# A change to a kernel

A Trainium2 kernel in raw Bass. Each change is traced through the code before it is run; then its result is given, and at the end why.

## The inputs

From the reference program:

~~~python
D_MODEL = 1024
BATCH = 1
SEQ = 1024
DEPTH = 1
HEAD_DIM = 64
ATTN_HEADS_PER_GROUP = 8
DILATED_GROUPS = ((128, 1), (512, 4), (2048, 16))
N_GROUPS = 3
ATTN_WIDTH = ATTN_HEADS_PER_GROUP * HEAD_DIM
N_ATTN_HEADS = N_GROUPS * ATTN_HEADS_PER_GROUP
QBLOCK = 128
N_BUCKETS = 32
MAX_DISTANCE = 2048
RWKV_HEADS = 8
RWKV_HEAD_SIZE = 64
RWKV_WIDTH = RWKV_HEADS * RWKV_HEAD_SIZE
DECAY_LORA = 64
AAA_LORA = 64
GN_EPS = 64e-5
RMS_EPS = 1e-6
QKV_COLS = 3 * N_GROUPS * ATTN_WIDTH
OFF_ATTN_GATE = QKV_COLS
OFF_RWKV = OFF_ATTN_GATE + ATTN_WIDTH
RWKV_SHIFT_COLS = 3 * RWKV_WIDTH + DECAY_LORA + AAA_LORA
OFF_RWKV_GATE = OFF_RWKV + RWKV_SHIFT_COLS
OFF_MERGE = OFF_RWKV_GATE + RWKV_WIDTH
IN_COLS = OFF_MERGE + 2 * D_MODEL
DEPTH_2 = 2
N_A_LAYERS = DEPTH_2 // 2
N_B_LAYERS = DEPTH_2 - N_A_LAYERS
CHUNK = 128
A_WIDTH = 2 * D_MODEL
A_GROUPS = 8
A_GROUP_CH = A_WIDTH // A_GROUPS
N_Q_HEADS = D_MODEL // HEAD_DIM
N_KV_HEADS = 4
Q_PER_KV = N_Q_HEADS // N_KV_HEADS
def setup_inputs(seed=0):
    out = dict(first_inputs(seed))
    for name, value in second_inputs(seed + 1).items():
        if name != "x":
            out[name + "_2"] = value
    return out
def setup_inputs(seed=0):
    import zlib
    import numpy as np
    out = dict(_drawn_inputs(seed))
    spreads = {}
    factors = {'rwkv_ln_b': 5.25, 'a_ln_g_2': 2.926, 'a_ln_b_2': 6.997}
    for name, (base, spread) in spreads.items():
        noise = np.random.default_rng([zlib.crc32(name.encode()), seed]).standard_normal(out[name].shape)
        drawn = base * np.exp(spread * noise) if base else spread * noise
        out[name] = __import__('jax').numpy.asarray(drawn.astype(out[name].dtype))
    for name, factor in factors.items():
        out[name] = (out[name] * factor).astype(out[name].dtype)
    return out
~~~

## The kernel

This version passes the check below. Parts that the changes do not touch are left out, as marked.

~~~python
from contextlib import ExitStack
import math
import numpy as np
import concourse.bass as bass
from concourse import mybir
F32 = mybir.dt.float32
F32R = mybir.dt.float32r
ALU = mybir.AluOpType
ACT = mybir.ActivationFunctionType
P = 128
T = 1024
D = 1024
HALF = 512
KT = D // P
PAIRS = 4
# ... lines 16 to 19 left out
NCH = T // C
# ... lines 21 to 27 left out
EPS = 1e-6
# ... lines 29 to 34 left out
    ident = np.eye(P)
    blocks = (r[:, None] // C == r[None, :] // C)
    ones = np.ones((P, P))
# ... lines 38 to 79 left out
def build(nc, d, out):
    ctx = ExitStack()
    with ctx:
        base = (nc.sbuf_base + 255) // 256 * 256
        def at(name, kb, shape, dt=F32):
            n = int(np.prod(shape[1:])) * 4
            assert kb * KB + n <= 207 * KB + 512, (name, kb, n)
            return nc.alloc_sbuf_tensor_at(name, list(shape), dt, offset=base + int(kb * KB))
        def sem(name):
            return ctx.enter_context(nc.semaphore(name))
        G = [nc.alloc_psum_tensor(f"gemm{h}", [P, HALF], F32) for h in range(2)]
        S2 = nc.alloc_psum_tensor("scores", [P, 2 * HALF], F32)
        PT2 = nc.alloc_psum_tensor("probs_t", [P, 2 * HALF], F32)
        PV = nc.alloc_psum_tensor("weighted", [P, HALF], F32)
        MB = nc.alloc_psum_tensor("max_rows", [P, HALF], F32)
# ... lines 95 to 100 left out
        ident = cst[:, 0:128]
        blocks = cst[:, 128:256]
        ones = cst[:, 256:384]
# ... lines 104 to 111 left out
        gain = {n: prm[:, 8 * i:8 * i + 8] for i, n in enumerate(
            ("pre_norm_gain", "post_norm_gain", "a_pre_g_2", "a_post_g_2", "kv_norm_g_2", "b_pre_g_2", "b_post_g_2"))}
# ... lines 114 to 173 left out
        xt2 = at("x_again", 128, [P, KT, T])
        nsq = at("norm_squares", 192, [P, T])
# ... lines 176 to 181 stand in the diff
        vg_first = [at(f"mlp_vg_first{b}", 178 + 8 * b, [P, HALF]) for b in range(2)]
        vln = at("mlp_v", 128, [P, 8, AW])
# ... lines 184 to 190 left out
        sg = at("mlp_s", 196, [P, T])
        vg = at("mlp_vg", 124, [P, T])
# ... lines 193 to 204 stand in the diff
        pr2 = at("prob2", 76, [P, 2, 4, 256])
        pts2 = at("prob2_t", 84, [P, 4, 256])
        scaled_s = at("scaled_product2", 92, [P, 2, HALF])
# ... lines 208 to 211 left out
        x3_stage, ident_r = at("x3_stage", 204, [P, HALF]), at("ident_r", 206, [P, P], F32R)
# ... lines 213 to 219 left out
        x2_d = nc.dram_tensor("x2_scratch", (P, KT, T), F32).ap()
# ... lines 221 to 223 left out
        def unit(name, w, rows, col, nk=KT):
# ... lines 225 to 251 left out
        U_O = len(units)
        for j in range(KT):
            unit("wo", d["w_out"][0], 0, j * P)
        U_V = len(units)
# ... lines 256 to 262 left out
        U_AO = len(units)
# ... lines 264 to 266 left out
        U_KV = len(units)
# ... lines 268 to 270 left out
        U_QZ = len(units)
# ... lines 272 to 274 left out
        U_BO = len(units)
        for ch in range(2):
# ... lines 277 to 289 left out
        LOW_AFTER = {U_QZ + 5: (0,), U_QZ + 7: (1,), U_QZ + 10: (2,), U_QZ + 12: (3,), U_QZ + 15: (4,), U_QZ + 16: (5,), U_QZ + 17: (6, 7)}
        O_FIRST, O_SECOND = (4, 5, 6, 7), (6, 7, 4, 5)
# ... lines 292 to 305 stand in the diff
                slot_before[u] = last_in[u % 2]
                last_in[u % 2] = u
# ... lines 308 to 313 left out
        SQ_BASE = 28
# ... lines 315 to 317 left out
        ADD_BASE = 21
        ADDS = KT - 2
        sq_add = {U_O + 3: [(SQ_OUT, None, 1)], U_O + 4: [(SQ_OUT, None, 2)], U_O + 6: [(SQ_OUT, None, 3)],
                  U_O + 7: [(SQ_OUT, 0, 4), (SQ_OUT, 0, 5), (SQ_OUT, 0, 6)], U_V: [(SQ_OUT, 1, 6)],
                  U_V + 1: [(SQ_X2, 0, 1), (SQ_OUT, 1, 7), (SQ_X2, 0, 2), (SQ_X2, 0, 3), (SQ_OUT, 1, 4), (SQ_X2, 0, 4), (SQ_X2, 0, 5), (SQ_X2, 0, 6)],
                  U_V + 3: [(SQ_X2, 1, k) for k in range(1, 7)]}
# ... lines 324 to 331 stand in the diff
            counts.update({"in": SIDE_IN, "norm": SIDE_NORM, "bonus": SIDE_BONUS if p else SIDE_BONUS + 4})
            counts.update({f"amat{f}": SIDE_AMAT[f] for f in range(4)})
# ... lines 334 to 336 left out
            first = sorted(range(3 * NCH), key=lambda i: (i % 3 == 0, i))
# ... lines 338 to 354 left out
        def bank_of(u, h):
            return run_no[u, h] % 2
# ... lines 357 to 361 left out
        den_slots = {20 * p + (28 if p < LAST else 26): p for p in range(PAIRS)}
        weight_slots = {20 * p + (29 if p < LAST else 26): p for p in range(PAIRS)}
# ... lines 364 to 369 stand in the diff
            first = n == 0 if g == 0 else (n % 2 == 0 if g == 1 else True)
            return (1,) if first else (0, 1)
# ... lines 372 to 391 left out
        def E(name):
# ... lines 393 to 399 stand in the diff
        g_evac = [E("gemm_evac0"), E("gemm_evac1")]
        bias_in = [E("bias_in0"), E("bias_in1")]
# ... lines 402 to 407 stand in the diff
            last = max(run_no[u, h] for h in range(2)) if u < U_BO else 2 * u + 1
            eng.wait_ge(g_full[last % 2], last // 2 + 1)
        def weight_part(u, low, ks):
            n = ks.stop - ks.start
            if u == U_END - 1:
# ... lines 413 to 418 stand in the diff
            else:
                c0 = 1024 + P * ks.start
                row = wx_v[:, 2 * w_extra[u] + low, c0:c0 + P * n]
            return row.rearrange("p (k c) -> p k c", c=P)
        def weight_tile(u, low, k):
            return weight_part(u, low, slice(k, k + 1))[:, 0, :]
        @block.sync
        def _(sp):
# ... lines 427 to 430 left out
            for u in range(2, U_END):
                name, src, nk = units[u]
                sp.wait_ge(E("w_split"), u - 1)
                dst = raw[:, u % 2, 0:nk, :]
                if u >= U_BO:
                    dst = raw[:, u % 2].rearrange("p k c -> p (k c)").rearrange("p (k n) -> p k n", k=2)
                sp.dma_start(dst, src).then_inc(w_raw[u % 2], 16)
# ... lines 438 to 447 left out
        def _(pool):
            Q = Own(pool, E("pool_chain"))
            def parts(n, size):
                return [slice(i, min(i + size, n)) for i in range(0, n, size)]
            for u in range(U_END):
                nk, s = units[u][2], u % 2
                pool.wait_ge(w_raw[s], 16 * (u // 2 + 1))
                if U_KV <= u < U_BO:
                    g = gain["kv_norm_g_2" if u < U_QZ else "b_pre_g_2"]
                    pool.wait_ge(E("prm_in"), 32)
                    for ks in parts(KT, 2):
                        Q(pool.tensor_tensor(raw[:, s, ks, :], raw[:, s, ks, :], g[:, ks].unsqueeze(2).to_broadcast([P, 2, P]), ALU.mult))
                if u in (U_O + 4, U_O + 5):
# ... lines 461 to 466 stand in the diff
                    Q(pool.tensor_copy(weight_part(u, 0, ks), raw[:, s, ks, :]))
                for ks in parts(nk, 2):
                    Q(pool.tensor_tensor(weight_part(u, 1, ks), raw[:, s, ks, :], weight_part(u, 0, ks).bitcast(F32), ALU.subtract), E("w_split") if ks.stop == nk else None)
                for i in LOW_AFTER.get(u, ()):
# ... lines 471 to 481 stand in the diff
                    for ts in parts(n, 256):
                        cs = slice(first + ts.start, first + ts.stop)
                        Q(pool.tensor_tensor(sq_buf[0][:, cs], sq_buf[0][:, cs], sq_buf[1][:, cs], ALU.add), E("sq_added") if ts.stop == n else None)
                for k in y2_add.get(u, ()):
                    pool.wait_ge(E("sq"), SQ_BASE + k + 1)
                    for ts in parts(T, 256):
                        Q(pool.tensor_tensor(sq_buf[0][:, ts], sq_buf[0][:, ts], sq_buf[1][:, ts], ALU.add), E("sq_added") if ts.stop == T else None)
                for p in range(PAIRS - 1):
                    i = u - 2 - (U_SIDE[p + 1] - 4)
                    if 0 <= i < 3:
                        for h in range(2):
                            pool.wait_ge(*emptied(u - 2, h))
# ... lines 494 to 496 left out
        def _(pe):
            def gemm_step(u, h, k, hi, lo, start=True, stop_=True):
                nk, b = units[u][2], bank_of(u, h)
                if k == 0:
# ... lines 501 to 512 stand in the diff
                for k in range(units[u][2]):
                    if ready:
                        ready(k, h)
                    gemm_step(u, h, k, hi, lo, start, stop_)
            def moving(hi, lo):
                return (lambda k, h: hi[:, k, HALF * h:HALF * h + HALF]), (lambda k, h: lo[:, k, HALF * h:HALF * h + HALF])
# ... lines 519 to 528 left out
            def v_rows(gi):
                u = 10 * (gi // 3) + 3 * (gi % 3) + 2
                for h in range(2):
                    pe.wait_ge(*emptied(u, h))
# ... lines 533 to 538 left out
            def scores(c):
                p, g, t = quads[c]
                gi = 3 * p + g
                for h in range(2):
                    pe.wait_ge(*emptied(10 * p + 3 * g + 1, h))
# ... lines 544 to 552 left out
            def transposes(c):
# ... lines 554 to 557 left out
                pe.wait_ge(E("v_rows"), 2 * (3 * p + g) + 2)
# ... lines 559 to 590 left out
            def spread_weight(p, b):
                th, g = b // 3, b % 3
                pe.wait_ge(E("w_low"), p + 1)
                if 6 * p + b > 0:
                    pe.wait_ge(E("blended"), 6 * p + b)
                pe.matmul(MB[:], pick[:, th * P:th * P + P], weight[p][:, g, :], start=True, stop=True).then_inc(E("w_spread"), 1)
# ... lines 597 to 773 left out
            for j in range(KT):
                for i, src in enumerate((OA, OR)):
# ... lines 776 to 804 stand in the diff
                    gemm_half(U_O + j, h, *MG, ready=(lambda k, h: pe.wait_ge(E("low_part"), PART["m"] + k + 1)) if j == 0 and h == 0 else None)
# ... lines 806 to 815 left out
            def h2_ready(k, h):
                pe.wait_ge(E("low_part"), PART["h2"] + KT * h + k + 1)
            def v_rows_of(g):
                pe.wait_ge(E("scaled_used"), 2 * g + 2)
                if 2 * g > 0:
                    pe.wait_ge(E("vln_rows"), 2 * g)
                for t in range(2):
                    src = vg_first[t][:] if g < 4 else vg[:, halves[t]]
# ... lines 824 to 868 left out
            def y_ready(k0):
                return lambda k, h: pe.wait_ge(E("low_part"), PART["y"] + k0 + k + 1)
            for j in range(KT):
                for kh in range(2):
                    u = U_AO + 2 * j + kh
# ... lines 874 to 905 stand in the diff
                for x, hh, ti in pairwise:
                    n = 2 * t + ti
# ... lines 908 to 912 left out
            def transposes2(c):
# ... lines 914 to 916 left out
                for x, hh, ti in quad:
                    for b in key_blocks2(2 * t + ti):
                        m = pe.transpose(PT2[:, x * 256 + b * P:x * 256 + b * P + P], pr2[:, c % 2, x, b * P:b * P + P], ident)
# ... lines 920 to 925 stand in the diff
                    n = 2 * t + ti
# ... lines 927 to 944 stand in the diff
                if 0 <= c - 2 < 4 * QP:
# ... lines 946 to 950 left out
                if s in x3_slot:
# ... lines 952 to 957 stand in the diff
                for kk in range(2):
                    k, ws = 2 * kp + kk, slice(4 * kk, 4 * kk + 4)
# ... lines 960 to 964 left out
                    first = m0 if kk == 0 else first
                return first, m
            def bank_free(n):
# ... lines 968 to 975 left out
                else:
                    pe.wait_ge(g_evac[n - 6], outs_at_end)
            for ch in range(2):
# ... lines 979 to 985 stand in the diff
                                bank_free(n)
                            else:
                                pe.wait_ge(E("bo_mul"), n + 1)
                        for kp in kps:
                            first, m = out_part(n, U_BO + 4 * ch + kp)
                        if ch == 1 and kps[0] == 0 and n == 0:
                            first.then_inc(w_used, 1)
# ... lines 993 to 997 left out
        def _(dve):
# ... lines 999 to 1029 left out
                    V(v.tensor_copy(vrows[:, gi % 2, 4 * t:4 * t + 4, :], PT2[:, HALF * t:HALF * t + HALF].rearrange("p (n c) -> p n c", n=4)), E("v_rows"))
# ... lines 1031 to 1065 left out
            def weight_low(p):
                dve.wait_ge(E("w_high"), p + 1)
                V(v.tensor_tensor(weight[p][64:98], rw_max[:], weight[p][0:34].bitcast(F32), ALU.subtract), E("w_low"))
# ... lines 1069 to 1078 left out
            def mixed_in(i):
                dst = (lora[:], *raw_of)[i]
                for h in range(2):
                    dve.wait_ge(*emptied(U_R + i, h))
# ... lines 1083 to 1134 left out
                V(v.tensor_tensor(olo[:, k, :], oF[:, k, :] if k >= 4 else oA[k][:], ohi[:, k, :].bitcast(F32), ALU.subtract), E("low_part"))
# ... lines 1136 to 1263 left out
            def merged_low(j):
                dve.wait_ge(E("high_part"), PART["m"] + j + 1)
                V(v.scalar_tensor_tensor(mlo[:, j, 0, :], gates[:, 2 * j + 1, :], 0.5, mhi[:, j, :].bitcast(F32), ALU.mult, ALU.subtract), E("low_part"))
            for j in range(KT):
                u = U_M + 2 * j
                dve.wait_ge(E(f"load_{j // 2}"), 32)
                for i in range(2):
                    for h in range(2):
                        cs = slice(HALF * h, HALF * h + HALF)
                        wait_full(dve, u + i, h)
                        V(v.scalar_tensor_tensor(gates[:, 2 * j + i, cs], gates[:, 2 * j + i, cs], 1.0, G[h][:], ALU.add, ALU.mult), emptied(u + i, h))
                V(v.tensor_tensor(gates[:, 2 * j + 1, :], gates[:, 2 * j, :], gates[:, 2 * j + 1, :], ALU.add), E("merged"))
                if j:
# ... lines 1277 to 1288 stand in the diff
                dve.wait_ge(E("rstd_full"), norms[0])
            def rstd_in_sbuf(n):
                dve.wait_ge(E("nrs"), n)
            half_n = [0]
            def scaled(u, h, dst):
                n = half_n[0]
                half_n[0] += 1
                wait_full(dve, u, h)
                if n - 1 > 0:
                    dve.wait_ge(E("scaled_used"), n - 1)
                V(v.tensor_tensor(dst, G[bank_of(u, h)][:], nrs[:, HALF * h:HALF * h + HALF], ALU.mult), emptied(u, h))
            g_, g2 = gain["post_norm_gain"], gain["a_pre_g_2"]
            def x2_tile(h, k):
                cs = slice(HALF * h, HALF * h + HALF)
                V(v.scalar_tensor_tensor(y1[:, k, cs], y1[:, k, cs], g_[:, k:k + 1], S2[:, cs], ALU.mult, ALU.mult))
                V(v.tensor_tensor(y1[:, k, cs], y1[:, k, cs], xt2[:, k, cs], ALU.add), E("x2"))
            def h2_low(h, k):
                cs = slice(HALF * h, HALF * h + HALF)
                dve.wait_ge(E("high_part"), PART["h2"] + KT * h + k + 1)
                V(v.scalar_tensor_tensor(h2lo[:, k, cs], y1[:, k, cs], g2[:, k:k + 1], h2hi[:, k, cs].bitcast(F32), ALU.mult, ALU.subtract), E("low_part"))
# ... lines 1309 to 1324 left out
            def gate_z(i):
# ... lines 1326 to 1328 left out
                for h in range(2):
                    dve.wait_ge(E("scaled_used"), 32 + 4 * i + 3 + h)
# ... lines 1331 to 1379 left out
            for i in range(16):
# ... lines 1381 to 1390 left out
                dve.wait_ge(E("scaled_used"), 32 + 4 * i + 2)
# ... lines 1392 to 1394 left out
            for i in range(16):
# ... lines 1396 to 1423 stand in the diff
                dve.wait_ge(E("exp_done"), len(quads) + c)
                for x, hh, ti in quad:
                    lo = P if 2 * t + ti == 0 else 0
                    col = c % 2 * 4 + x
# ... lines 1428 to 1443 left out
            def gated2(c):
                i, t = c // 4, c % 4
                dve.wait_ge(E("pv_full"), len(quads) + c + 1)
                cs = slice(256 * t, 256 * t + 256)
# ... lines 1448 to 1450 left out
            for s in range(S_SLOTS + 1):
# ... lines 1452 to 1457 left out
                for is_z, i, u, h in ends_in.get(s - 1, ()):
                    if is_z:
                        dve.wait_ge(E("scaled_used"), 100 + 2 * i + h + 1)
# ... lines 1461 to 1471 left out
                for is_z, i, u, h in ends_in.get(s, ()):
                    if is_z:
                        scaled(u, h, scaled_s[:, h, :])
                    else:
                        cs = slice(HALF * h, HALF * h + HALF)
# ... lines 1477 to 1479 left out
            acc = (MB[:], S2[:, 0:HALF], S2[:, HALF:], PT2[:, 0:HALF], PT2[:, HALF:], PV[:], G[0][:], G[1][:])
# ... lines 1481 to 1485 left out
            for n in range(8):
                var = row_var[:, n:n + 1]
# ... lines 1488 to 1494 stand in the diff
        @block.scalar
        def _(act):
            A = Own(act, E("act_chain"))
            a = nc.scalar
            act.dma_start(ident, d["shape_consts"][:, 0:128]).then_inc(E("ident_in"), 16)
# ... lines 1500 to 1722 left out
            for k in range(3, 8):
                if k - 3 > 0:
                    act.wait_ge(E("pair_done"), k - 3)
                if k >= 6:
                    act.wait_ge(E("low_part"), PART["o"] + 3 * (k - 6) + 1)
# ... lines 1728 to 1731 left out
            act.wait_ge(w_used, U_O)
# ... lines 1733 to 1735 left out
            def root(n0=0, n1=8, copied=None):
                roots[0] += 1
                act.wait_ge(E("norm_var"), roots[0])
                A(a.activation(stat[:, 344 + n0:344 + n1], stat[:, 344 + n0:344 + n1], ACT.Sqrt), E("norm_sd"))
                if copied:
                    act.wait_ge(E("rstd_full"), roots[0])
                    cs = slice(copied[0] * P, copied[1] * P)
                    A(a.activation(nrs[:, cs], S2[:, cs], ACT.Copy), E("nrs"))
            def square_part(src, k, cs, first, added):
                if added:
                    act.wait_ge(E("sq_added"), added)
                A(a.activation(sq_buf[0 if first else 1][:, cs], src[:, k, cs], ACT.Square), E("sq"))
            def out_half(j, h):
                wait_full(act, U_O + j, h)
# ... lines 1750 to 1752 left out
            def x2_part(h, k):
                cs = slice(HALF * h, HALF * h + HALF)
                act.wait_ge(E("x2"), KT * h + k + 1)
                act.dma_start(x2_d[:, k, cs], y1[:, k, cs]).then_inc(E("x2_out"), 16)
                A(a.activation(h2hi[:, k, cs], y1[:, k, cs], ACT.Copy, scale=g2[:, k:k + 1]), E("high_part"))
                if k == 0:
                    act.wait_ge(E("sq_used"), 1 if h == 0 else 2)
# ... lines 1760 to 1774 left out
            def v_gelu(g, b):
# ... lines 1776 to 1778 left out
                act.wait_ge(*emptied(U_V + i, h))
                src, dst = (scaled_first[b][:], vg_first[b][:]) if g < 4 else (scaled_g[:, b, :], vg[:, HALF * b:HALF * b + HALF])
# ... lines 1781 to 1791 left out
            act.wait_ge(E("low_part"), PART["h2"] + 2 * KT)
            act.dma_start(wsr[:], d["a_w_s_2"][0].rearrange("g t s -> t g s")).then_inc(E("ws_in"), 16)
            act.dma_start(bsb[:], d["a_b_s_2"][0:1].to_broadcast([P, 8, P])).then_inc(E("ws_in"), 16)
# ... lines 1795 to 1813 stand in the diff
                for h in range(2):
                    act.wait_ge(*emptied(U_UZ + 2 * i, h))
# ... lines 1816 to 1825 left out
                for h in range(2):
                    act.wait_ge(*emptied(U_UZ + 2 * i + 1, h))
                    A(a.activation(zg[:, HALF * h:HALF * h + HALF], scaled_g[:, h, :], ACT.Tanh, scale=0.5), E("scaled_used"))
            act.wait_ge(w_used, U_AO)
            for i in range(16):
# ... lines 1831 to 1859 stand in the diff
                src = PT2[:].rearrange("p (n k) -> p n k", n=4)
# ... lines 1861 to 1863 left out
            def exps2(c):
# ... lines 1865 to 1867 left out
                for x, hh, ti in quad:
                    lo = P if 2 * t + ti == 0 else 0
                    col = c % 2 * 4 + x
# ... lines 1871 to 1878 left out
            def residual_rows(j):
                n, ch = j // 2, j % 2
# ... lines 1881 to 1884 left out
                act.dma_start(x3_d[n * P:(n + 1) * P, HALF * ch:HALF * ch + HALF], x3_stage[:]).then_inc(E("x3_out"), 16)
            for s in range(S_SLOTS + 1):
# ... lines 1887 to 1894 left out
                for is_z, i, u, h in ends_in.get(s, ()):
                    if is_z:
                        act.wait_ge(*emptied(u, h))
# ... lines 1898 to 1902 left out
            acc = (MB[:], S2[:, 0:HALF], S2[:, HALF:], PT2[:, 0:HALF], PT2[:, HALF:], PV[:], G[0][:], G[1][:])
            act.wait_ge(w_used, U_BO)
            act.wait_ge(E("x3_out"), 16 * 16)
            act.dma_start(gain_row[:], d["b_post_g_2"].to_broadcast([P, D])).then_inc(E("prm_in"), 16)
# ... lines 1907 to 1909 left out
            for n in range(8):
                act.wait_ge(E("bo_full"), n + 1)
                A(a.activation(sq_junk[:], acc[n], ACT.Square, accum_out=row_sq[:, n:n + 1]), E("squares"))
# ... lines 1913 to 1919 stand in the diff
_INS = ["x", "w_in", "rwkv_w_up", "rwkv_a_up", "w_up_attn", "w_up_rwkv", "w_out", "a_w_in_2", "a_w_s_2", "a_b_s_2", "a_w_out_2",
# ... lines 1921 to 1940 left out
~~~

## The check

Each version is built for the chip and then run in the instruction-level simulator with its race detector on. The run must end, and the outputs must be finite and agree with the reference within bounds. A version can fail by a data race, a semaphore race, a deadlock, NaN or inf, wrong values, a read of memory that it has not written, or a refusal by the build. The simulator fills memory that was never written with NaN and refuses most reads of bytes that still belong to an earlier tile.

## Change 1, to the kernel above

~~~diff
--- before.py
+++ after.py
@@ -176,6 +176,7 @@
         nsum = at("norm_sum", 196, [P, T])
         nrs = at("norm_rstd", 200, [P, T])
         sq_buf = (nsq, nsum)
+        x3_square = (nsum[:, HALF:T], nsum[:, 0:HALF])
         h2hi, h2lo = at("h2_hi", 32, [P, KT, T], F32R), at("h2_lo", 64, [P, KT, T], F32R)
         wx_o, wx_v = at("w_extra_out", 32, [P, 8, 2048], F32R), at("w_extra_v", 160, [P, 4, 2048], F32R)
         scaled_first = [at(f"scaled_first{b}", 162 + 8 * b, [P, HALF]) for b in range(2)]
@@ -193,12 +194,14 @@
         scaled_g = at("scaled_product", 120, [P, 2, HALF])
         yhi, ylo = at("mlp_y_hi", 32, [P, 16, T], F32R), at("mlp_y_lo", 128, [P, 8, AW], F32R)
         y2 = at("block2a_out", 96, [P, KT, T])
-        res = at("residual", 32, [P, KT, T])
-        xnhi, xnlo = at("xn_hi", 128, [P, KT, T], F32R), at("xn_lo", 160, [P, KT, T], F32R)
+        res = [at(f"residual{h}", 48 + 16 * h, [P, KT, HALF]) for h in range(2)]
+        xnhi = [at(f"xn_hi{h}", 128 + 32 * h, [P, KT, HALF], F32R) for h in range(2)]
+        xnlo = [at(f"xn_lo{h}", 144 + 32 * h, [P, KT, HALF], F32R) for h in range(2)]
+        wx_k = at("w_extra_kv", 32, [P, 2, 2, KT, P], F32R)
         kd = at("k_dup", 96, [P, 4, T])
-        vt2 = at("v_rows", 112, [P, 8, 256])
+        v_pairs = at("v_rows", 112, [P, 2, 2, 2, 256])
         q2 = at("q2_t", 120, [P, 2, T])
-        v2T = at("v2_t", 192, [P, T])
+        v2T = [[at(f"v2_t{j}{h}", 124 - 4 * j + 2 * h, [P, HALF]) for h in range(2)] for j in range(2)]
         ys = at("swa_y", 32, [P, QP, T])
         zs2 = at("z2_silu", 64, [P, 2, T])
         neg2 = at("neg_logits2", 72, [P, 4, 256])
@@ -292,14 +295,17 @@
         halves_run = [(0, 0), (1, 0), (0, 1), (1, 1)] + [(u, h) for u in range(2, U_O + 4) for h in range(2)]
         halves_run += [(U_O + j, 0) for j in O_FIRST] + [(U_O + j, 1) for j in O_SECOND]
         halves_run += [(U_V + i, h) for h in range(2) for i in range(4)]
-        halves_run += [(u, h) for u in range(U_V + 4, U_BO) for h in range(2)]
+        halves_run += [(u, h) for u in range(U_V + 4, U_KV) for h in range(2)]
+        halves_run += [(U_KV + j, h) for h in range(2) for j in range(4)]
+        halves_run += [(u, h) for u in range(U_QZ, U_BO) for h in range(2)]
         run_no = {uh: n for n, uh in enumerate(halves_run)}
         out_no, outs = {}, [0, 0]
         for n, (u, h) in enumerate(halves_run):
             out_no[u, h] = outs[n % 2]
             outs[n % 2] += not (U_AO <= u < U_KV and (u - U_AO) % 2 == 0)
         outs_at_end = outs[0]
-        w_extra = {U_O + 4: 0, U_O + 5: 1, U_V + 2: 0, U_V + 3: 1}
+        w_extra = {U_O + 4: 0, U_O + 5: 1, U_V + 2: 0, U_V + 3: 1, U_KV + 1: 0, U_KV + 2: 1}
+        in_max_rows = ((U_KV + 2, 0), (U_KV + 2, 1))
         slot_before, last_in = {}, [None, None]
         for u in range(U_END):
             if u not in w_extra:
@@ -324,8 +330,9 @@
         y2_add = {}
         for k in range(1, KT - 1):
             y2_add.setdefault(U_AO + 2 * k + 3, []).append(k)
-        HALF_STEPS = 3
         SUMS_AT_Y2 = 4
+        SQ_X3 = SQ_BASE + KT + 1
+        ADD_X3 = ADD_BASE + ADDS
         def side_plan(p):
             total = 16 * (U_SIDE[p + 1] - U_SIDE[p])
             counts = {f"pre{f}": SIDE_PRE[f] * (p > 0) for f in range(4)}
@@ -364,6 +371,8 @@
         low_slots = {20 * p + (30 if p < LAST else 27): p for p in range(PAIRS)}
         blend_slots = {20 * p + 31 + b: (p, b) for p in range(LAST) for b in range(6)}
         oa_slots = {20 * p + 38: p for p in range(LAST)}
+        def v_block(n):
+            return v_pairs[:, n % 4 // 2, n // 4, n % 2, :]
         def stat_bank(p, j):
             return (MB[:], S2[:, 0:HALF], S2[:, HALF:], MB[:])[j] if p == LAST else MB[:]
         def key_blocks(g, n):
@@ -393,7 +402,7 @@
             if name not in made:
                 made[name] = sem(name)
             return made[name]
-        PART = {"o": 0, "m": 8, "h2": 16, "y": 32, "xn": 48, "ys": 56}
+        PART = {"o": 0, "m": 8, "h2": 16, "y": 32, "xn": 48, "ys": 64}
         w_raw = [E("w_raw0"), E("w_raw1")]
         g_full = [E("gemm_full0"), E("w_used")]
         w_used = g_full[1]
@@ -402,6 +411,8 @@
         block = ctx.enter_context(nc.Block())
         def emptied(u, h):
             return g_evac[bank_of(u, h)], out_no[u, h] + 1
+        def product(u, h):
+            return MB if (u, h) in in_max_rows else G[bank_of(u, h)]
         def wait_full(eng, u, h):
             eng.wait_ge(g_full[bank_of(u, h)], run_no[u, h] // 2 + 1)
         def wait_used(eng, u):
@@ -413,6 +424,8 @@
                 return (wlo_x if low else whi_x)[:, ks, :]
             if u not in w_extra:
                 return (wlo if low else whi)[:, u % 2, ks, :]
+            if u >= U_KV:
+                return wx_k[:, w_extra[u], low, ks, :]
             if u < U_V:
                 c0 = 1536 + P * (ks.start % 4)
                 row = wx_o[:, 4 * w_extra[u] + 2 * low + ks.start // 4, c0:c0 + P * n]
@@ -461,6 +474,8 @@
                     pool.wait_ge(E("low_part"), PART["m"] + KT)
                 elif u in (U_V + 2, U_V + 3):
                     wait_used(pool, U_O + 5)
+                elif u in w_extra:
+                    wait_used(pool, U_KV - 2)
                 elif 2 <= u < U_END - 1:
                     wait_used(pool, slot_before[u])
                 for ks in parts(nk, 4):
@@ -471,11 +486,6 @@
                     pool.wait_ge(E("high_part"), PART["ys"] + i + 1)
                     for ts in parts(T, 256):
                         Q(pool.tensor_tensor(yslo[:, i, ts], ys[:, i, ts], yshi[i][:, ts].bitcast(F32), ALU.subtract), E("xn_low") if ts.stop == T else None)
-                if u == U_KV + 1:
-                    for k in range(KT):
-                        pool.wait_ge(E("high_part"), PART["xn"] + k + 1)
-                        for ts in parts(T, 256):
-                            Q(pool.tensor_tensor(xnlo[:, k, ts], y2[:, k, ts], xnhi[:, k, ts].bitcast(F32), ALU.subtract), E("xn_low") if ts.stop == T else None)
                 for made_at, h, k in sq_add.get(u, ()):
                     pool.wait_ge(E("sq"), made_at[h, k])
                     first, n = (0, T) if h is None else (HALF * h, HALF)
@@ -501,12 +511,12 @@
                     if h == 0:
                         pe.wait_ge(E("w_split"), u + 1)
                     if start and out_no[u, h]:
-                        pe.wait_ge(g_evac[b], out_no[u, h])
+                        pe.wait_ge(g_evac[b], out_no[u, h] - ((u, h) in in_max_rows))
                 first, last = start and k == 0, stop_ and k == nk - 1
-                w_high, w_low = weight_tile(u, 0, k), weight_tile(u, 1, k)
-                pe.matmul(G[b][:], w_high, hi(k, h), start=first, stop=False)
-                pe.matmul(G[b][:], w_high, lo(k, h), start=False, stop=False)
-                m = pe.matmul(G[b][:], w_low, hi(k, h), start=False, stop=last)
+                w_high, w_low, dst = weight_tile(u, 0, k), weight_tile(u, 1, k), product(u, h)
+                pe.matmul(dst[:], w_high, hi(k, h), start=first, stop=False)
+                pe.matmul(dst[:], w_high, lo(k, h), start=False, stop=False)
+                m = pe.matmul(dst[:], w_low, hi(k, h), start=False, stop=last)
                 if k == nk - 1:
                     m.then_inc(g_full[b], 1)
             def gemm_half(u, h, hi, lo, ready=None, start=True, stop_=True):
@@ -776,29 +786,29 @@
                     for h in range(2):
                         gemm_half(U_M + 2 * j + i, h, *src, ready=(lambda k, h: pe.wait_ge(E("low_part"), PART["o"] + 4 * i + k + 1)) if j + h == 0 else None)
             steps = [0]
-            def sum_cols(buf, n0, n1, start, stop_):
+            def sum_cols(buf, n0, n1, start, stop_, into=PV):
                 for i in range(n0, n1):
-                    m = pe.matmul(PV[:, i:i + 1], buf[:, i * P:i * P + P], ones[:, 0:1], start=start and i == n0, stop=stop_ and i == n1 - 1)
+                    m = pe.matmul(into[:, i:i + 1], buf[:, i * P:i * P + P], ones[:, 0:1], start=start and i == n0, stop=stop_ and i == n1 - 1)
                 return m
-            def sum_half(h, last, added, made_at):
+            def sum_half(h, last, added, made_at, into=PV):
                 pe.wait_ge(E("sq_added"), added)
-                sum_cols(sq_buf[0], 4 * h, 4 * h + 4, True, False)
+                sum_cols(sq_buf[0], 4 * h, 4 * h + 4, True, False, into)
                 pe.wait_ge(E("sq"), made_at)
-                sum_cols(sq_buf[1], 4 * h, 4 * h + 4, False, True).then_inc(E("sq_used"), 1)
+                sum_cols(sq_buf[1], 4 * h, 4 * h + 4, False, True, into).then_inc(E("sq_used"), 1)
             def spread_cols(n0, n1):
                 steps[0] += 1
                 pe.wait_ge(E("rstd"), steps[0])
                 for i in range(n0, n1):
                     m = pe.transpose(S2[:, i * P:i * P + P], stat[:, 344 + i:345 + i].to_broadcast([P, P]), ident)
                 m.then_inc(E("rstd_full"), 1)
-            def sum_y2():
-                pe.wait_ge(E("sq_added"), ADD_BASE + ADDS)
-                sum_cols(sq_buf[0], 0, 8, True, False)
-                pe.wait_ge(E("sq"), SQ_BASE + KT)
-                sum_cols(sq_buf[1], 0, 8, False, True).then_inc(E("sq_used"), 1)
-            def sum_x3(k):
-                pe.wait_ge(E("sq"), SQ_BASE + KT + k + 1)
-                sum_cols(sq_buf[k % 2], 0, 8, k == 0, k == KT - 1).then_inc(E("sq_used"), 1)
+            def sum_y2(h):
+                sum_half(h, KT - 1, ADD_BASE + ADDS, SQ_BASE + KT + h, MB)
+            def sum_x3_first(k):
+                pe.wait_ge(E("sq"), SQ_X3 + k + 1)
+                sum_cols(sq_buf[k % 2], 0, 4, k == 0, k == KT - 1).then_inc(E("sq_used"), 1)
+            def sum_x3_second():
+                pe.wait_ge(E("sq_added"), ADD_X3 + KT - 1)
+                sum_cols(sq_buf[0], 4, 8, True, True).then_inc(E("sq_used"), 1)
             MG = moving(mhi, mlo[:, :, 0, :])
             for j in range(4):
                 for h in range(2):
@@ -874,32 +884,58 @@
                     src = (lambda k, h, kh=kh: yhi[:, 8 * kh + k, HALF * h:HALF * h + HALF],
                            lambda k, h, kh=kh: ylo[:, 4 * h:4 * h + 4, (8 * kh + k) * P:(8 * kh + k + 1) * P])
                     for h in range(2):
-                        gemm_half(u, h, *src, ready=y_ready(8 * kh) if j == 0 else None, start=kh == 0, stop_=kh == 1)
-            sum_y2()
-            spread_cols(0, 8)
-            XN = moving(xnhi, xnlo)
+                        if u < U_KV - 1 or h == 0:
+                            gemm_half(u, h, *src, ready=y_ready(8 * kh) if j == 0 else None, start=kh == 0, stop_=kh == 1)
+                            continue
+                        for k in range(KT):
+                            gemm_step(u, h, k, *src, False, True)
+                            if k == 2:
+                                sum_y2(0)
+                            if k == 4:
+                                spread_cols(0, 4)
+            XN = (lambda k, h: xnhi[h][:, k, :]), (lambda k, h: xnlo[h][:, k, :])
             for k in range(KT):
-                sum_x3(k)
-                pe.wait_ge(E("xn_low"), k + 1)
-                for h in range(2):
-                    gemm_step(U_KV, h, k, *XN)
-            spread_cols(0, 8)
-            for j in range(4):
-                if j:
-                    for h in range(2):
-                        gemm_half(U_KV + j, h, *XN)
-                if j >= 2:
-                    for h in range(2):
-                        pe.wait_ge(*emptied(U_KV + j, h))
-                    if j - 2 > 0:
-                        pe.wait_ge(E("v2_rows"), j - 2)
-                    for n in range(8):
-                        m = pe.transpose(PT2[:, n * P:n * P + P], v2T[:, n * P:n * P + P], ident)
-                    m.then_inc(E("v2_tr"), 1)
+                pe.wait_ge(E("low_part"), PART["xn"] + k + 1)
+                for j in range(2):
+                    gemm_step(U_KV + j, 0, k, *XN)
+                if k == 0:
+                    sum_y2(1)
+                else:
+                    sum_x3_first(k - 1)
+                if k == 4:
+                    spread_cols(4, 8)
+            sum_x3_first(KT - 1)
+            for k in range(KT):
+                gemm_step(U_KV + 2, 0, k, *XN)
+                if k == 2:
+                    spread_cols(0, 4)
+            gemm_half(U_KV + 3, 0, *XN)
+            for k in range(KT):
+                pe.wait_ge(E("low_part"), PART["xn"] + KT + k + 1)
+                for j in range(2):
+                    gemm_step(U_KV + j, 1, k, *XN)
+            def v_rows2(j, h):
+                pe.wait_ge(*emptied(U_KV + 2 + j, h))
+                if h:
+                    pe.wait_ge(E("v2_rows"), j + 1)
+                for n in range(4):
+                    m = pe.transpose(PT2[:, (4 * j + n) * P:(4 * j + n + 1) * P], v2T[j][h][:, n * P:n * P + P], ident)
+                m.then_inc(E("v2_tr"), 1)
+            for j in range(2):
+                v_rows2(j, 0)
+            for k in range(KT):
+                gemm_step(U_KV + 2, 1, k, *XN)
+                if k == 1:
+                    sum_x3_second()
+                if k == 4:
+                    spread_cols(4, 8)
+            gemm_half(U_KV + 3, 1, *XN)
             def key_blocks2(n):
                 return (1,) if n == 0 else (0, 1)
             def scores2(c):
                 i, t = c // 4, c % 4
+                if c == 0:
+                    pe.wait_ge(E("scaled_used"), 100)
                 for h in range(2):
                     pe.wait_ge(*emptied(unit_q[i], h))
                 pe.wait_ge(E("ttr_done"), len(quads) + c)
@@ -920,6 +956,8 @@
                 m.then_inc(E("pt_full"), 1)
             def weighted2(c):
                 i, t = c // 4, c % 4
+                if c == 0:
+                    pe.wait_ge(E("v2_rows"), 4)
                 pe.wait_ge(E("pt_done"), len(quads) + c + 1)
                 pe.wait_ge(E("pv_free"), len(quads) + c)
                 for ti in range(2):
@@ -927,18 +965,17 @@
                     bs = key_blocks2(n)
                     for b in bs:
                         for hh in range(2):
-                            m = pe.matmul(PV[rows2[hh], ti * P:ti * P + P], vt2[:, n - 1 + b, 64 * (i // 2):64 * (i // 2) + 64], pts2[:, 2 * hh + ti, b * P:b * P + P],
+                            m = pe.matmul(PV[rows2[hh], ti * P:ti * P + P], v_block(n - 1 + b)[:, 64 * (i // 2):64 * (i // 2) + 64], pts2[:, 2 * hh + ti, b * P:b * P + P],
                                           start=b == bs[0], stop=b == 1)
                 m.then_inc(E("pv_full"), 1)
-            pe.wait_ge(E("v2_rows"), 2)
-            pe.wait_ge(E("scaled_used"), 100)
             def residual_rows(j):
                 n, ch = j // 2, j % 2
                 pe.wait_ge(E("x3_sb"), j + 1)
                 for i in range(4):
                     o = MB[:, i * P:i * P + P]
-                    pe.matmul(o, xnhi[:, 4 * ch + i, n * P:n * P + P], ident_r[:], start=True, stop=False)
-                    m = pe.matmul(o, xnlo[:, 4 * ch + i, n * P:n * P + P], ident_r[:], start=False, stop=True)
+                    rows = slice(n % 4 * P, n % 4 * P + P)
+                    pe.matmul(o, xnhi[n // 4][:, 4 * ch + i, rows], ident_r[:], start=True, stop=False)
+                    m = pe.matmul(o, xnlo[n // 4][:, 4 * ch + i, rows], ident_r[:], start=False, stop=True)
                 m.then_inc(E("x3_rows"), 1)
             for s in range(S_SLOTS):
                 c = s - 3
@@ -952,6 +989,9 @@
                     residual_rows(x3_slot[s])
                 for e in range(step_in[s], step_in[s + 1]):
                     gemm_step(U_QZ + e // 16, e // 8 % 2, e % 8, *XN)
+                if s == 0:
+                    for j in range(2):
+                        v_rows2(j, 1)
             acc = (MB[:], S2[:, 0:HALF], S2[:, HALF:], PT2[:, 0:HALF], PT2[:, HALF:], PV[:], G[0][:], G[1][:])
             def out_part(n, u):
                 kp = (u - U_BO) % 4
@@ -979,7 +1019,7 @@
                 for kps in ((0,), (1,), (2,), (3,)) if ch == 0 else ((0,), (1,), (2, 3)):
                     for kp in kps:
                         pe.wait_ge(E("w_split"), U_BO + 4 * ch + kp + 1)
-                        pe.wait_ge(E("xn_low"), KT + 2 * kp + 2)
+                        pe.wait_ge(E("xn_low"), 2 * kp + 2)
                     for n in range(8):
                         if kps[0] == 0:
                             if ch == 0:
@@ -1277,12 +1317,12 @@
                     merged_low(j - 1)
             merged_low(KT - 1)
             norms = [0]
-            SUMS_DONE = (1, 3, 4, 5, 5 + KT)
-            def rstd(n0=0, n1=8):
+            SUMS_DONE = (1, 3, 4, 5, 6, 6 + KT, 7 + KT)
+            def rstd(n0=0, n1=8, sums=PV):
                 norms[0] += 1
                 col = stat[:, 344 + n0:344 + n1]
                 dve.wait_ge(E("sq_used"), SUMS_DONE[norms[0] - 1])
-                V(v.tensor_scalar(col, PV[:, n0:n1], 1.0 / D, EPS, ALU.mult, ALU.add), E("norm_var"))
+                V(v.tensor_scalar(col, sums[:, n0:n1], 1.0 / D, EPS, ALU.mult, ALU.add), E("norm_var"))
                 dve.wait_ge(E("norm_sd"), norms[0])
                 V(v.reciprocal(col, col), E("rstd"))
             def rstd_in_psum():
@@ -1396,28 +1436,69 @@
                 dve.wait_ge(E("high_part"), PART["y"] + i + 1)
                 V(v.tensor_tensor(ylo[:, :, i * P:i * P + P], vln[:, :, i * P:i * P + P], yhi[:, i, :].bitcast(F32).rearrange("p (n t) -> p n t", n=8),
                                   ALU.subtract), E("low_part"))
-            rstd()
+            g_ = gain["a_post_g_2"]
+            def x3_tile(h, k):
+                cs = slice(HALF * h, HALF * h + HALF)
+                V(v.scalar_tensor_tensor(y2[:, k, cs], y2[:, k, cs], g_[:, k:k + 1], S2[:, cs], ALU.mult, ALU.mult))
+                V(v.tensor_tensor(y2[:, k, cs], y2[:, k, cs], res[h][:, k, :], ALU.add), E("x3"))
+            def xn_low(h, k):
+                cs = slice(HALF * h, HALF * h + HALF)
+                dve.wait_ge(E("high_part"), PART["xn"] + KT * h + k + 1)
+                V(v.tensor_tensor(xnlo[h][:, k, :], y2[:, k, cs], xnhi[h][:, k, :].bitcast(F32), ALU.subtract), E("low_part"))
+            def x3_square_added(k):
+                dve.wait_ge(E("sq"), SQ_X3 + KT + k + 1)
+                acc = sq_buf[0][:, HALF:T]
+                V(v.tensor_tensor(acc, acc, x3_square[(k - 1) % 2], ALU.add), (E("sq_added"), ADD_X3 + k))
+            def key_part(j, h):
+                scaled(U_KV + j, h, scaled_s[:, j, :])
+            def value_part(j, h):
+                u = U_KV + 2 + j
+                wait_full(dve, u, h)
+                V(v.tensor_tensor(v2T[j][h][:], product(u, h)[:], nrs[:, HALF * h:HALF * h + HALF], ALU.mult), emptied(u, h))
+            def value_rows(j, h):
+                dve.wait_ge(E("v2_tr"), 2 * h + j + 1)
+                rows = PT2[:, HALF * j:HALF * j + HALF].rearrange("p (a b c) -> p a b c", a=2, b=2)
+                V(v.tensor_copy(v_pairs[:, :, h, :, j * P:j * P + P], rows), E("v2_rows"))
+            rstd(0, 4, MB)
             rstd_in_psum()
-            dve.wait_ge(E("res_in"), 16)
-            g_ = gain["a_post_g_2"]
+            dve.wait_ge(E("res_in0"), 16)
             for k in range(KT):
-                V(v.scalar_tensor_tensor(y2[:, k, :], y2[:, k, :], g_[:, k:k + 1], S2[:], ALU.mult, ALU.mult))
-                V(v.tensor_tensor(y2[:, k, :], y2[:, k, :], res[:, k, :], ALU.add), E("x3"))
-            rstd()
-            rstd_in_sbuf(3)
+                x3_tile(0, k)
+                if k:
+                    xn_low(0, k - 1)
+                if k == 3:
+                    rstd(4, 8, MB)
+            xn_low(0, KT - 1)
+            rstd_in_psum()
+            dve.wait_ge(E("res_in1"), 16)
+            for k in range(KT):
+                x3_tile(1, k)
+                if k:
+                    xn_low(1, k - 1)
+                if k > 1:
+                    x3_square_added(k - 1)
+                if k == 0:
+                    rstd(0, 4)
+                if k == 1:
+                    rstd_in_sbuf(3)
+                    for j in range(2):
+                        key_part(j, 0)
+                if k == 3:
+                    value_part(0, 0)
+                if k == 5:
+                    value_part(1, 0)
+            xn_low(1, KT - 1)
+            x3_square_added(KT - 1)
+            rstd(4, 8)
             for j in range(2):
-                for h in range(2):
-                    scaled(U_KV + j, h, scaled_s[:, h, :])
+                value_rows(j, 0)
+            rstd_in_sbuf(4)
             for j in range(2):
-                u = U_KV + 2 + j
-                for h in range(2):
-                    cs = slice(HALF * h, HALF * h + HALF)
-                    wait_full(dve, u, h)
-                    if j > 0:
-                        dve.wait_ge(E("v2_tr"), j)
-                    V(v.tensor_tensor(v2T[:, cs], G[h][:], nrs[:, cs], ALU.mult), emptied(u, h))
-                dve.wait_ge(E("v2_tr"), j + 1)
-                V(v.tensor_copy(vt2[:, :, j * P:j * P + P], PT2[:].rearrange("p (n c) -> p n c", n=8)), E("v2_rows"))
+                key_part(j, 1)
+            for j in range(2):
+                value_part(j, 1)
+            for j in range(2):
+                value_rows(j, 1)
             def biased2(c):
                 i, t = c // 4, c % 4
                 dve.wait_ge(E("s_full"), len(quads) + c + 1)
@@ -1488,7 +1569,7 @@
                 dve.wait_ge(E("squares"), 4 + 8 + n + 1)
                 V(v.scalar_tensor_tensor(var, row_sq[:, 8 + n:9 + n], 1.0 / D, row_sq[:, n:n + 1], ALU.mult, ALU.add), E("norm_var"))
                 V(v.tensor_tensor(yg[:, n, HALF:], acc[n], gain_row[:, HALF:], ALU.mult))
-                dve.wait_ge(E("norm_sd"), 5 + n + 1)
+                dve.wait_ge(E("norm_sd"), 7 + n + 1)
                 V(v.reciprocal(var, var))
                 dve.wait_ge(E(f"load_{n}"), 48 if n < 4 else 32)
                 V(v.scalar_tensor_tensor(yg[:, n, :], yg[:, n, :], var, x3r[:, n, :], ALU.mult, ALU.add), E("row_done"))
@@ -1795,19 +1876,19 @@
             for g in range(3, 16):
                 for b in range(2):
                     v_gelu(g, b)
-            def square(src, k, norm):
+            def square(src, k):
                 if k < 2:
-                    act.wait_ge(E("sq_used"), SUMS_AT_Y2 + norm)
-                elif norm == 0:
+                    act.wait_ge(E("sq_used"), SUMS_AT_Y2)
+                else:
                     act.wait_ge(E("sq_added"), ADD_BASE + k - 1)
-                else:
-                    act.wait_ge(E("sq_used"), SUMS_AT_Y2 + 1 + k - 1)
-                A(a.activation(sq_buf[min(k, 1) if norm == 0 else k % 2][:], src[:, k, :], ACT.Square), E("sq"))
+                A(a.activation(sq_buf[min(k, 1)][:], src[:, k, :], ACT.Square), E("sq"))
+            def product_part(u, dst, j, h):
+                wait_full(act, u, h)
+                A(a.activation(dst[:, j, HALF * h:HALF * h + HALF], G[h][:], ACT.Copy), emptied(u, h))
             def product_tile(u, dst, j):
                 for h in range(2):
-                    wait_full(act, u, h)
-                    A(a.activation(dst[:, j, HALF * h:HALF * h + HALF], G[h][:], ACT.Copy), emptied(u, h))
-                square(dst, j, 0)
+                    product_part(u, dst, j, h)
+                square(dst, j)
             for i in range(16):
                 if i > 0:
                     act.wait_ge(E("u_used"), i)
@@ -1831,29 +1912,63 @@
                 act.wait_ge(E("y_mlp"), i + 1)
                 A(a.activation(yhi[:, i, :].rearrange("p (n t) -> p n t", n=8), vln[:, :, i * P:i * P + P], ACT.Copy), E("high_part"))
             load_table(ACT.Sqrt)
-            for j in range(KT):
-                if j == KT - 1:
+            for j in range(KT - 1):
+                product_tile(U_AO + 2 * j + 1, y2, j)
+            for h in range(2):
+                cs = slice(HALF * h, HALF * h + HALF)
+                if h == 0:
                     act.wait_ge(w_used, U_KV - 1)
-                    act.dma_start(res[:], x2_d).then_inc(E("res_in"), 16)
-                product_tile(U_AO + 2 * j + 1, y2, j)
-            root()
+                    act.dma_start(res[h][:], x2_d[:, :, cs]).then_inc(E(f"res_in{h}"), 16)
+                product_part(U_KV - 1, y2, KT - 1, h)
+                if h == 0:
+                    act.wait_ge(E("sq_added"), ADD_BASE + ADDS)
+                else:
+                    act.dma_start(res[h][:], x2_d[:, :, cs]).then_inc(E(f"res_in{h}"), 16)
+                A(a.activation(sq_buf[1][:, cs], y2[:, KT - 1, cs], ACT.Square), E("sq"))
+                if h == 0:
+                    root(0, 4)
+            def x3_part(h, k):
+                cs = slice(HALF * h, HALF * h + HALF)
+                act.wait_ge(E("x3"), KT * h + k + 1)
+                A(a.activation(xnhi[h][:, k, :], y2[:, k, cs], ACT.Copy), E("high_part"))
+                if h == 0:
+                    act.wait_ge(E("sq_used"), SUMS_AT_Y2 + 1 if k < 2 else SUMS_AT_Y2 + 2 + k - 1)
+                    dst = sq_buf[k % 2][:, cs]
+                else:
+                    if k == 0:
+                        act.wait_ge(E("sq_used"), SUMS_AT_Y2 + 2)
+                    elif k == 2:
+                        act.wait_ge(E("sq_used"), SUMS_AT_Y2 + 2 + KT)
+                    elif k > 2:
+                        act.wait_ge(E("sq_added"), ADD_X3 + k - 2)
+                    dst = x3_square[(k - 1) % 2] if k else sq_buf[0][:, cs]
+                A(a.activation(dst, y2[:, k, cs], ACT.Square), E("sq"))
+            lo_ = slice(0, 64)
+            def key_copies(j, h):
+                act.wait_ge(*emptied(U_KV + j, h))
+                cs = slice(HALF * h, HALF * h + HALF)
+                for m in range(2):
+                    src = scaled_s[(lo_, hi_)[m], j, :]
+                    A(a.activation(kd[lo_, 2 * j + m, cs], src, ACT.Copy))
+                    A(a.activation(kd[hi_, 2 * j + m, cs], src, ACT.Copy), E("scaled_used") if m else None)
             for k in range(KT):
-                act.wait_ge(E("x3"), k + 1)
-                A(a.activation(xnhi[:, k, :], y2[:, k, :], ACT.Copy), E("high_part"))
-                square(y2, k, 1)
-            root(copied=(0, 8))
+                if k == 3:
+                    root(4, 8)
+                x3_part(0, k)
+            for k in range(KT):
+                if k == 1:
+                    root(0, 4, (0, 4))
+                x3_part(1, k)
+                if k in (4, 5):
+                    if k == 4:
+                        act.wait_ge(E("low_part"), PART["xn"] + KT)
+                    key_copies(k - 4, 0)
+            root(4, 8, (4, 8))
             load_table(ACT.Exp)
             A(a.activation(ident_r[:], ident, ACT.Copy), E("x3_sb"))
-            lo_ = slice(0, 64)
-            act.wait_ge(E("xn_low"), 8)
+            act.wait_ge(E("low_part"), PART["xn"] + 2 * KT)
             for j in range(2):
-                for h in range(2):
-                    act.wait_ge(*emptied(U_KV + j, h))
-                    cs = slice(HALF * h, HALF * h + HALF)
-                    for m in range(2):
-                        src = scaled_s[(lo_, hi_)[m], h, :]
-                        A(a.activation(kd[lo_, 2 * j + m, cs], src, ACT.Copy))
-                        A(a.activation(kd[hi_, 2 * j + m, cs], src, ACT.Copy), E("scaled_used") if m else None)
+                key_copies(j, 1)
             def copy_back2(c):
                 act.wait_ge(E("pt_full"), len(quads) + c + 1)
                 act.wait_ge(E("pv_full"), len(quads) + c)
@@ -1913,7 +2028,7 @@
             for n in range(8):
                 act.wait_ge(E("bo_full"), 8 + n + 1)
                 A(a.activation(sq_junk[:], acc[n], ACT.Square, accum_out=row_sq[:, 8 + n:9 + n]), E("squares"))
-                act.wait_ge(E("norm_var"), 5 + n + 1)
+                act.wait_ge(E("norm_var"), 7 + n + 1)
                 A(a.activation(row_var[:, n:n + 1], row_var[:, n:n + 1], ACT.Sqrt), E("norm_sd"))
 _VECTORS = ["pre_norm_gain", "post_norm_gain", "a_pre_g_2", "a_post_g_2", "kv_norm_g_2", "b_pre_g_2", "b_post_g_2", "rwkv_shift_mix",
             "rwkv_w0", "rwkv_a0", "rwkv_k_k", "rwkv_k_a", "rwkv_r_k", "rwkv_ln_w", "rwkv_ln_b", "a_ln_g_2", "a_ln_b_2"]
~~~

### Trace

1. Hunks in diff order.
- `x3_square` names the two halves of `nsum` (196-200 KB).
- `res`, `xnhi`, `xnlo` are split per half; `wx_k` is added at 32; `v_pairs` stands for `vt2` at the same 112, and `v2T` is re-placed.
- `halves_run` reorders the KV units; `w_extra` gains U_KV+1 and U_KV+2; `in_max_rows` sends (U_KV+2, h) to MB.
- `SQ_X3`, `ADD_X3`, `v_block`, `PART["ys"]`, `product` and the `weight_part` branch change.
- Pool waits for U_KV-2 on the extra weights and loses the xnlo work.
- PE: `gemm_step`, the sums, the KV schedule, `v_rows2`, moved waits, `residual_rows`, `xn_low`.
- DVE: `SUMS_DONE`, `rstd`, the x3/key/value schedule, `norm_sd`.
- ACT: `square`, `product_part`, split DMAs, `x3_part`, `key_copies`, `norm_var`.

2. Space. `wx_k` is 2·2·8·128·4 = 16 KB (32-48). `res` covers 48-64 and 64-80. xnhi0 is 128-144, xnlo0 144-160, xnhi1 160-176, xnlo1 176-192. y2 is 96-128, 4 KB per k; kd lies on y2[0..3], v_pairs on y2[4..5], v2T[1] on y2[6], v2T[0] on y2[7], halves aligned. Nothing grows past the limit that `at` asserts.

3. Does `wx_k` overwrite live yhi? yhi starts at 32 with 4 KB per k, so 32-48 is k 0..3, last read by U_KV-2 (kh=0). `wait_used(pool, U_KV - 2)` covers both halves. res[0] is k 4..7, also kh=0; `act.wait_ge(w_used, U_KV - 1)` means (U_KV-2, 1) finished. res[1] is k 8..11, read by U_KV-1; its DMA follows `product_part(U_KV - 1, y2, KT - 1, 1)`, whose wait_full covers that half. All three are closed.

4. Does xnhi0 land on ylo while PE still runs U_KV-1 h=1? x3_tile(0) can begin after the spread at k==4, with k 5..7 left. ylo rows are 8 KB per n; h=1 reads n 4..7, which is 160-192. xnhi0/xnlo0 occupy 128-160, the finished h=0 rows. xnhi1 and xnlo1 follow the later spread.

5. Counts. sq: 28 + 7 for j 0..6 = 35, then 36 and 37 per half; sum_y2(h) waits 36+h and SQ_X3 = 37. sq_used: 4 before, sum_y2(0) 5, sum_y2(1) 6, first x3 sums 7..14, second 15. `SUMS_DONE = (1, 3, 4, 5, 6, 6 + KT, 7 + KT)` agrees. Norms go from five to seven, so `7 + n + 1` agrees in both places. nrs reaches 3 and 4. high_part runs 48..63, so "ys" = 64; low_part matches. xn_low now counts only yslo, hence `2 * kp + 2`. sq_added is 27 before and 27+k after each DVE add; PE had already waited on 27, so Pool and DVE increments do not overlap. The tuple passed to V has the form of `emptied(...)`, already used there.

6. First half, is there a cycle? ACT root(0,4) needs sum_y2(0), issued after k==2 of (U_KV-1, 1); that needs sq 36 and sq_added 27, both earlier. PE resumes after rstd 4. ACT x3_part(0,2) needs sq_used 7, i.e. sum_x3_first(0) in PE trip k=1, which needs low_part 50; DVE reaches xn_low(0,1) after x3_tile(0,2). ACT root(4,8) precedes x3_part(0,3) and needs DVE rstd after xn_low(0,2); PE trip k=4 needs xn_low(0,4), later. The last trip, square (0,7), needs sq_used 12, PE trip k=6. No cycle.

7. Second half. DVE rstd(0,4) at k==0 needs sq_used 14, reached once (0,7) is copied and squared. ACT's root(0,4,(0,4)) comes after x3_part(1,0), so xn_low(1,0) does not starve; PE spreads inside (U_KV+2,0) at k==2. Then key_part runs. (U_KV+3,0) needs key_part(1,0). (U_KV,1) needs value_part(0,0), at DVE k==3, whose source precedes it on PE. sum_x3_second needs sq_added 34, after value_part(1,0) at k==5, from (U_KV+3,0), already issued. (U_KV+3,1) needs key_part(1,1), which needs nrs 4 from the spread at k==4 of (U_KV+2,1). This also runs through.

8. Banks and MB. KV run parity: units +0 and +2 take semaphore 0, +1 and +3 semaphore 1, in both halves. With X evacuations before, (U_KV+2,0) waits X+1-1 = X, and (U_KV+2,1) waits X+3-1 = X+2, which means the first MB product is out. MB's sums are read by rstd(4,8,MB), ordered before by spread_cols(4,8) in the KV loop. sum_y2(1) restarts MB while columns 0..3 are already consumed. On `first_mm`, the Trainium skill's PSUM page says only bits are cleared, over the whole bank; no group is open there, since sum_y2(0) ended. The G[1] accumulation being interleaved is in another bank.

9. S2 bank 0 is rewritten for x3 only after rstd 6, issued after all x3_tile(0,·); bank 1 after rstd 7, after x3_tile(1,·). ACT copies bank 0 while DVE reads bank 1, and that page gives clean access on different banks. PT2 bank j: v_rows2(j,1) waits `v2_rows` j+1, the read of bank j.

10. Square buffers. (1,1) goes to nsum upper half, (1,2) to nsum lower half after sq_used 14, (1,3) reuses the upper after sq_added 28. Each x3_square_added(k) reads `(k - 1) % 2`, the same slot, after sq 37+8+k+1. Closed.

11. Overwritten y2. kd h0 copies wait low_part 56, ACT's own squares precede them. v2T[·][0] follows the product of U_KV+2, which follows sum_x3_first(7) and hence every first-half square. value_rows and v2T[·][1] follow x3_square_added(7). Closed.

12. Moved waits. transposes2(0) writes PT2 before `v2_rows` 4 is waited for. Could it overwrite rows not yet copied? Its probabilities derive from biased2(0), which stands after value_rows(1,1) in the strict FIFO of VectorE and depends on it in the chain; PE cannot reach it early. q2 on top of v2T: the q branch is in DVE's loop, after value_rows waited v2_tr 4. DVE's wait for v2_tr 3 and 4 is met after slot 0's gemm steps, which need KV evacuations and Pool's `w_split` of U_QZ if the slot holds at most one unit.

13. Values. `v_block(n)` = [n%4//2, n//4, n%2]; the rearrange a,b gives n = 2a+b within half h. They match. `residual_rows` takes half n//4, rows n%4. scaled_s alternates by j; n = 98 waits 97, the copy of n = 96.

14. Hidden lines: `x3_slot` and `step_in`. residual_rows(0) in slot 0 could touch MB before value_part(0,1) reads it; any slot after the first U_QZ step is protected by g_evac. `HALF_STEPS` has no printed reader left. Neither is guessed at.

15. Weighing: no printed line gives a fault. The riskiest access is the second product in MB, closed by `out_no[u, h] - ((u, h) in in_max_rows)` together with the rstd waits. The forecast is a pass, with residual doubt over slot placement.

Verdict before the run: it passes the check (chance of passing: 80 in 100).

### Result

The version passed the check. It also gave the right result on a Trainium2 chip.

## Why change 1 passed

A near version failed with a semaphore race:

~~~text
SemaphoreRace: Activation (I-28052) increments semaphore 248:res_in from 16 to 32 and is not ordered after DVE (I-23852)'s wait for it >= 16, which can be met by Activation (I-28039) (incremented it to 16) and also by this update: on hardware the wait may pass after either.
~~~

From that version to this one:

~~~diff
--- before.py
+++ after.py
@@ -1020,5 +1020,5 @@
                     for kp in kps:
                         pe.wait_ge(E("w_split"), U_BO + 4 * ch + kp + 1)
-                        pe.wait_ge(E("xn_low"), KT + 2 * kp + 2)
+                        pe.wait_ge(E("xn_low"), 2 * kp + 2)
                     for n in range(8):
                         if kps[0] == 0:
@@ -1462,5 +1462,5 @@
             rstd(0, 4, MB)
             rstd_in_psum()
-            dve.wait_ge(E("res_in"), 16)
+            dve.wait_ge(E("res_in0"), 16)
             for k in range(KT):
                 x3_tile(0, k)
@@ -1471,5 +1471,5 @@
             xn_low(0, KT - 1)
             rstd_in_psum()
-            dve.wait_ge(E("res_in"), 32)
+            dve.wait_ge(E("res_in1"), 16)
             for k in range(KT):
                 x3_tile(1, k)
@@ -1919,10 +1919,10 @@
                 if h == 0:
                     act.wait_ge(w_used, U_KV - 1)
-                    act.dma_start(res[h][:], x2_d[:, :, cs]).then_inc(E("res_in"), 16)
+                    act.dma_start(res[h][:], x2_d[:, :, cs]).then_inc(E(f"res_in{h}"), 16)
                 product_part(U_KV - 1, y2, KT - 1, h)
                 if h == 0:
                     act.wait_ge(E("sq_added"), ADD_BASE + ADDS)
                 else:
-                    act.dma_start(res[h][:], x2_d[:, :, cs]).then_inc(E("res_in"), 16)
+                    act.dma_start(res[h][:], x2_d[:, :, cs]).then_inc(E(f"res_in{h}"), 16)
                 A(a.activation(sq_buf[1][:, cs], y2[:, KT - 1, cs], ACT.Square), E("sq"))
                 if h == 0:
~~~

The easiest break is the x2 reload, which one DMA did in the kernel before and two now do. Each has its own semaphore, `E(f"res_in{h}")`. DVE waits `res_in0` before the first-half `x3_tile` loop and `res_in1` before the second, each for 16. Each semaphore has one producer, so only the right DMA can satisfy its wait.

The diff also lowers PE's `xn_low` wait by KT. With the Pool's xnlo loop gone, the printed lines raise `xn_low` only to 8, so the near version's first wait, for 10, could not be met either; the message does not report that second fault.

The near version counted both DMAs on `res_in`, with waits for 16 and 32. The message names the pair: Activation I-28052 raises `res_in` from 16 to 32 and is not ordered after DVE I-23852's wait for 16, which I-28039 was meant to meet. ACT issues the second DMA after `product_part(U_KV - 1, y2, KT - 1, 1)`, and no printed line makes that follow DVE's wait or the first DMA's completion.

The deciding rule is the one behind the message: no increment that is ordered neither after a wait nor after the increments that the wait counts may also be able to meet that wait. The Trainium skill's DMA page gives the hardware side. Engines finish independently, so two DMAs in flight on one semaphore can fill a count of 16 before the first has landed, and `res[0]` could be read stale. The near version on a chip is not run. The earlier kernel had one DMA and one wait on `res_in`, so nothing else could meet it.

The MB sharing is kept right by the wait reduced by `in_max_rows` together with the `rstd` waits in `spread_cols`, as steps 8 and 15 say; this version gave the right result on the chip.

The trace in hindsight. The forecast was right. Steps 5 to 8 decided it: `sq_used` 5, 6, 14 and 15, `sq` 36 and 37, `sq_added` 34 and the MB waits X and X+2 all recount.

The trace missed the near fault. Step 3 checked which bytes the two reload DMAs overwrite, but no step asked what increments meet the `res_in0` and `res_in1` waits.

Step 12 rested on a guess about slot 0 ("at most one unit"), and step 14 left `x3_slot` and `step_in` open. The pass and the chip result show no failure from either, without printing the slots.

To carry over. When one DMA is split into several whose completions are awaited separately, check that each wait's semaphore cannot also be raised by a later DMA whose increment is ordered neither after that wait nor after the increments that it counts. A semaphore per DMA in flight, as here, settles it.
